# A change to a kernel

A Trainium2 kernel in Tile for eight cores. Each change is traced through the code before it is run; then its result is given, and at the end why.

## The inputs

From the reference program:

~~~python
D_MODEL = 1024
BATCH = 1
SEQ = 128
DEPTH = 2
DEC_BATCH = 1
DEC_SEQ = 256
PAST_LEN = 128
GRID_W = 64
N_MIXERS = 2
N_CONV_LAYERS = (DEPTH + 1) // 2
N_MLA_LAYERS = DEPTH // 2
N_MOD = 6
CONV_WIDTH = 31
CONV_PAD = CONV_WIDTH // 2
N_HEADS = 16
QK_NOPE_DIM = 128
ROPE_DIM = 64
QK_HEAD_DIM = QK_NOPE_DIM + ROPE_DIM
V_HEAD_DIM = 128
Q_LORA_RANK = 512
KV_LORA_RANK = 256
AXIS_ROPE_DIM = ROPE_DIM // 2
ROPE_BASE = 10000.0
Q_BLOCK = 128
D_FF = 2816
N_EXPERTS = 8
TOP_K = 2
D_FF_EXPERT = 1536
EPS = 1e-6
F32 = jnp.float32
kernel_name = 'hybrid_conv_mla_diffusion_step'
_drawn_inputs = setup_float32
def setup_float32(seed: int = 0) -> dict:
    key = jax.random.key(0)
    ks = iter(jax.random.split(key, 48))
    D = D_MODEL
    NC = N_CONV_LAYERS
    NM = N_MLA_LAYERS
    def w(shape, fan_in, mult=1.0):
        return jax.random.normal(next(ks), shape, F32) * (mult * fan_in ** -0.5)
    def gain(shape):
        return 1.0 + 0.1 * jax.random.normal(next(ks), shape, F32)
    def bias(shape):
        return 0.02 * jax.random.normal(next(ks), shape, F32)
    def nrm(shape):
        return jax.random.normal(next(ks), shape, F32)
    return {
        'x_prompt': nrm((BATCH, SEQ, D)),
        'x_sample': nrm((DEC_BATCH, DEC_SEQ, D)),
        'c': nrm((DEC_BATCH, D)),
        'cache_ckv': nrm((DEC_BATCH, NM, PAST_LEN, KV_LORA_RANK)),
        'cache_krope': nrm((DEC_BATCH, NM, PAST_LEN, ROPE_DIM)),
        'c_ctx': nrm((D,)),
        'ada_w': w((DEPTH, D, N_MOD * D), D, 0.5),
        'ada_b': bias((DEPTH, N_MOD * D)),
        'norm1_g': gain((DEPTH, D)),
        'norm2_g': gain((DEPTH, D)),
        'conv_pw1': w((NC, D, 2 * D), D),
        'conv_dw': w((NC, CONV_WIDTH, D), CONV_WIDTH),
        'conv_dw_b': bias((NC, D)),
        'conv_ln_g': gain((NC, D)),
        'conv_ln_b': bias((NC, D)),
        'conv_pw2': w((NC, D, D), D),
        'ffn_w1': w((NC, D, D_FF), D),
        'ffn_w3': w((NC, D, D_FF), D),
        'ffn_w2': w((NC, D_FF, D), D_FF),
        'mla_wdq': w((NM, D, Q_LORA_RANK), D),
        'mla_q_norm_g': gain((NM, Q_LORA_RANK)),
        'mla_wuq': w((NM, Q_LORA_RANK, N_HEADS * QK_HEAD_DIM), Q_LORA_RANK),
        'mla_wdkv': w((NM, D, KV_LORA_RANK + ROPE_DIM), D),
        'mla_kv_norm_g': gain((NM, KV_LORA_RANK)),
        'mla_wukv': w((NM, KV_LORA_RANK, N_HEADS * (QK_NOPE_DIM + V_HEAD_DIM)), KV_LORA_RANK),
        'mla_q_qk_g': gain((NM, QK_HEAD_DIM)),
        'mla_k_qk_g': gain((NM, QK_HEAD_DIM)),
        'mla_wo': w((NM, N_HEADS * V_HEAD_DIM, D), N_HEADS * V_HEAD_DIM),
        'moe_router': w((NM, D, N_EXPERTS), D),
        'moe_w1': w((NM, N_EXPERTS, D, D_FF_EXPERT), D),
        'moe_w3': w((NM, N_EXPERTS, D, D_FF_EXPERT), D),
        'moe_w2': w((NM, N_EXPERTS, D_FF_EXPERT, D), D_FF_EXPERT),
    }
def setup_float32(seed=0):
    import zlib
    import numpy as np
    out = dict(_drawn_inputs(seed))
    spreads = {}
    factors = {'cache_ckv': 3.126,
     'cache_krope': 4.005,
     'conv_dw_b': 3.602,
     'conv_ln_b': 5.497,
     'mla_q_norm_g': 5.183,
     'mla_q_qk_g': 4.236,
     'mla_k_qk_g': 7.446}
    for name, (base, spread) in spreads.items():
        noise = np.random.default_rng([zlib.crc32(name.encode()), seed]).standard_normal(out[name].shape)
        drawn = base * np.exp(spread * noise) if base else spread * noise
        out[name] = __import__('jax').numpy.asarray(drawn.astype(out[name].dtype))
    for name, factor in factors.items():
        out[name] = (out[name] * factor).astype(out[name].dtype)
    return out
def setup_inputs():
    return {k: jnp.asarray(v).astype(jnp.bfloat16) for k, v in setup_float32(0).items()}
~~~

## The kernel

This version passes the check below. Parts that the changes do not touch are left out, as marked.

~~~python
import numpy as np
import concourse.bass as bass
import concourse.tile as tile
from concourse import mybir
A = mybir.AluOpType
AF = mybir.ActivationFunctionType
AX = mybir.AxisListType
BF = mybir.dt.bfloat16
FH = mybir.dt.float16
F32 = mybir.dt.float32
F32R = mybir.dt.float32r
I32 = mybir.dt.int32
U32 = mybir.dt.uint32
RG = [list(range(8))]
ALL = ("core_a", "core_b", "hbm")
EPS = 1e-6
MAGIC = float(0x5F3759DF)
def input_shard_spec():
    return {
        "c": (None, ALL),
        "c_ctx": (ALL,),
        "ada_w": (None, ALL, None),
# ... lines 23 to 34 left out
def _consts():
# ... lines 36 to 45 left out
    C = np.ones((64, 384), np.float32)
    S = np.zeros((64, 384), np.float32)
# ... lines 48 to 55 left out
    C = np.concatenate([C, C], 0)
    S = np.concatenate([S, S], 0)
# ... lines 58 to 70 left out
def kernel(tc: tile.TileContext, ins: dict, outs: list) -> None:
    nc = tc.nc
    V, S, G, T = nc.vector, nc.scalar, nc.gpsimd, nc.tensor
# ... lines 74 to 78 left out
    def dep(inst, after):
        if after is not None:
            tc.add_manual_dep(inst.ins, after.ins.name,
                              mybir.DependencyInfo(mybir.DependencyClass.Sync, mybir.DependencyReason.DATA),
                              reason="gate")
        return inst
    with tc.sbuf_pool(name="w", bufs=1) as wp, tc.sbuf_pool(name="act", bufs=1) as ap, \
            tc.psum_pool(name="psa", bufs=4) as pa, tc.psum_pool(name="psb", bufs=2) as pb, \
            tc.psum_pool(name="pst", bufs=2) as pt:
        def big(name, shape, dt=BF):
            half = shape[1] * (shape[2] if len(shape) > 3 else 1) * shape[-1] <= 1536
            return ap.tile(shape, dt, name=name, tag="bigh" if half else "big6", bufs=4 if half else 2)
        def mmp(name, shape=(128, 384), dt=F32):
            return pa.tile(list(shape), dt, name=name, tag="mm")
        def stp(name, shape=(128, 48), dt=F32):
            return pb.tile(list(shape), dt, name=name, tag="st")
        def tpp(name, shape, dt=BF):
            return pt.tile(list(shape), dt, name=name, tag="tp")
        def hdt(name, dt=BF):
            return ap.tile([128, 512], dt, name=name, tag="hd", bufs=12)
        def xch(pairs, pat, kind="repeat"):
            with tc.collective(replica_groups=RG, shared_outs=[d for d, _ in pairs], sems=len(pairs)) as cc:
                incs = [cc.remote_dma_broadcast_einops(d, s_, remote_sem=r, **{kind: pat})
                        for (d, s_), r in zip(pairs, cc.sems)]
                for (d, _), r, inc in zip(pairs, cc.sems, incs):
                    cc.wait_inc(r, inc, acquire=[d])
        def ag(dst, src, pat):
            with tc.collective(replica_groups=RG, shared_outs=[dst], sems=1) as cc:
                (r,) = cc.sems
                inc = cc.remote_dma_broadcast_einops(dst, src, remote_sem=r, repeat=pat)
                cc.wait_inc(r, inc, acquire=[dst])
        def a2a(dst, src, pat="R p S f -> S p R f"):
            with tc.collective(replica_groups=RG, shared_outs=[dst], sems=1) as cc:
                (r,) = cc.sems
                inc = cc.remote_dma_broadcast_einops(dst, src, remote_sem=r, rearrange=pat)
                cc.wait_inc(r, inc, acquire=[dst])
        def bc(ap_, n):
            return ap_.unsqueeze(2).broadcast_to([ap_.shape[0], ap_.shape[1], n])
        def bmid(ap_, n):
            return ap_.unsqueeze(1).broadcast_to([ap_.shape[0], n, ap_.shape[1]])
        ident = wp.tile([128, 128], BF, name="ident")
        cond = wp.tile([128, 2], BF, name="cond")
        nc.sync.dma_start(out=cond[:, 0:1], in_=ins["c_ctx"][:].unsqueeze(1))
        nc.sync.dma_start(out=cond[:, 1:2], in_=ins["c"][0, :].unsqueeze(1))
        adapw = wp.tile([128, 4096], BF, name="adapw", tag="sh_f")
        ada0 = adapw[:, 0:2048]
        pw1 = adapw[:, 2048:4096].rearrange("p (k n) -> p k n", k=8)
        nc.sync.dma_start(out=ada0, in_=ins["ada_w"][0, :, 0:2048])
        nc.sync.dma_start(out=ident[:], in_=cid_d[:, :])
        v2 = wp.tile([128, 128], BF, name="v2")
# ... lines 129 to 134 left out
        v1 = wp.tile([128, 128], BF, name="v1")
# ... lines 136 to 138 left out
        v3 = wp.tile([32, 128], BF, name="v3")
        row = lambda t, k: ins[t][0, :].rearrange("(m p) -> m p", p=128)
        def const(name, val, rows=128, shape=(128, 128)):
            t = wp.tile(list(shape), BF, name=name)
            V.memset(t[:], val)
            return t
        dmy = wp.tile([128, 4], F32, name="dmy")
        V.memset(dmy[:], 1.0)
        epsb = wp.tile([128, 2], F32, name="epsb")
# ... lines 148 to 150 left out
        u = wp.tile([128, 432], BF, name="u")
# ... lines 152 to 160 left out
        identh = wp.tile([128, 128], FH, name="identh")
        V.tensor_copy(identh[:], ident[:])
        def warm(n, src=None, after=None):
            ps = stp("warm", (128, 512))
            src = wrm[:, 0:512] if src is None else src
            cols = src.free_size()
            for _ in range(n):
                dep(T.matmul(ps[:, 0:cols], lhsT=wrm[0:src.shape[0], 0:128], rhs=src, start=True, stop=True), after)
        def table(fn, src):
            if fn == AF.Abs_reciprocal_sqrt:
                S.activation(dmy[0:src.shape[0], 0:1], src, fn, scale=0.0, bias=dmy[0:src.shape[0], 1:2])
            else:
                S.activation(dmy[0:src.shape[0], 0:1], src, fn, scale=0.0)
        ARS = AF.Abs_reciprocal_sqrt
        def rsq_act(out, v, scale, eps=0):
            return S.activation(out, v, ARS, bias=epsb[0:v.shape[0], eps:eps + 1], scale=scale)
        def rsqrt(name, v, n, eng=V):
            y = ap.tile([128, n], F32, name="ry" + name, tag="ry", bufs=2)
            t = ap.tile([128, n], F32, name="rt" + name, tag="rt", bufs=2)
            eng.tensor_scalar(y[:].bitcast(I32), v.bitcast(I32), -0.5, MAGIC, A.mult, A.add)
            for _ in range(2):
                eng.tensor_tensor(t[:], y[:], y[:], A.mult)
                eng.scalar_tensor_tensor(t[:], t[:], -0.5, v, A.mult, A.mult)
                eng.scalar_tensor_tensor(y[:], t[:], 1.5, y[:], A.add, A.mult)
            return y
        table(AF.Tanh, dmy[:, 1:2])
        th = wp.tile([128, 2], F32, name="cth")
        S.activation(th[:], cond[:], AF.Tanh, scale=0.5)
        cs = wp.tile([128, 2], BF, name="cs")
        V.scalar_tensor_tensor(th[:], th[:], 1.0, cond[:], A.add, A.mult)
        V.tensor_scalar(cs[:], th[:], 0.5, None, A.mult)
        table(ARS, th[:, 0:1])
        warm(6)
        pse = stp("pse", (128, 16, 2))
        for m in range(16):
            T.matmul(pse[:, m, :], lhsT=ada0[:, 128 * m:128 * m + 128], rhs=cs[:], start=True, stop=True)
        pe = wp.tile([128, 32], F32, name="pe")
        pe_i = V.tensor_copy(pe[:], pse[:].rearrange("p m c -> p (m c)"))
        me8 = wp.tile([128, 8, 32], F32, name="me8")
        ag(me8[:], pe[:], "R p f -> S p R f")
        vT = wp.tile([128, 3, 128], F32, name="vT")
# ... lines 202 to 206 left out
        dwh = wp.tile([128, 31], F32, name="dwh")
        V.tensor_scalar(dwh[:], dwT, 0.5, None, A.mult)
        diag = wp.tile([128, 31, 128], BF, name="diag", tag="sh_c")
        def mkdiag(eng, k):
            return eng.tensor_scalar(diag[:, k, :], ident[:], dwT[:, k:k + 1], 0.5, A.mult, A.mult)
        ss = wp.tile([128, 3], F32, name="ss")
        junk = ap.tile([128, 1024], BF, name="junk", tag="xt")
        junk2 = wp.tile([128, 1024], BF, name="junk2", tag="sh_e")
# ... lines 215 to 218 left out
        dep(nc.sync.dma_start(out=pw1[:, :, 128:256], in_=pw1v[:, :, bass.ds(pid * 128 + 1024, 128)]), pe_i)
        rx = wp.tile([128, 3], F32, name="rx")
        rsq_act(rx[:], ss[:], 1.0 / 1024)
        table(AF.Tanh, rx[:, 0:1])
        dgx = wp.tile([128, 3, 128], FH, name="dgx")
        for t in range(3):
            V.tensor_scalar(dgx[:, t, :], ident[:], rx[:, t:t + 1], None, A.mult)
        dep(nc.sync.dma_start(out=pw1[:, :, 0:128], in_=pw1v[:, :, bass.ds(pid * 128, 128)]), pe_i)
# ... lines 227 to 232 left out
        for t in range(3):
            warm(3 if t < 2 else 2, xn[:, t, 0:512])
        mode = wp.tile([128, 16, 2], F32, name="mode")
        red = V.tensor_reduce(mode[:], me8[:].rearrange("p r (m c) -> p m c r", c=2), AX.X, A.add)
        V.tensor_tensor(mode[:], mode[:], bc(adab[:, 0:16], 2), A.add)
        g1e = wp.tile([128, 8, 2], F32, name="g1e")
        V.scalar_tensor_tensor(g1e[:], mode[:, 8:16, :], 1.0, bc(n1g(0), 2), A.add, A.mult)
        pw2t = [wp.tile([128, 4, 1024], BF, name="pw2%d" % i, tag=("sh_b", "sh_a1")[i]) for i in range(2)]
        pw2v = ins["conv_pw2"][0, :, :].rearrange("(k p) n -> p k n", p=128)
        adaLa = wp.tile([128, 4096], BF, name="adaLa", tag="sh_a0")
        dep(nc.gpsimd.dma_start(out=v3[4:12, :], in_=row("conv_ln_g", 8)), red)
        dep(nc.gpsimd.dma_start(out=v3[12:20, :], in_=row("conv_ln_b", 8)), red)
        dep(nc.gpsimd.dma_start(out=v3[20:24, :], in_=row("mla_q_norm_g", 4)), red)
        dep(nc.gpsimd.dma_start(out=v3[24:26, :], in_=row("mla_kv_norm_g", 2)), red)
        for i, nm_ in enumerate(("mla_q_qk_g", "mla_k_qk_g")):
            dep(nc.gpsimd.dma_start(out=v3[2 + i:3 + i, :], in_=ins[nm_][:, 0:128]), red)
            dep(nc.gpsimd.dma_start(out=v3[i:i + 1, 0:64], in_=ins[nm_][:, 128:192]), red)
        xo = wp.tile([48, 1024], BF, name="xo")
        dep(nc.sync.dma_start(out=xo[0:16, :], in_=ins["x_prompt"][0, bass.ds(pid * 16, 16), :]), red)
        for t in range(2):
            dep(nc.sync.dma_start(out=xo[16 + 16 * t:32 + 16 * t, :], in_=ins["x_sample"][0, bass.ds(pid * 16 + 128 * t, 16), :]), red)
        ropeO = wp.tile([128, 2, 32], BF, name="ropeO")
        dep(nc.sync.dma_start(out=ropeO[:].rearrange("p a b -> p (a b)"), in_=own_d[bass.ds(pid * 128, 128), :]), red)
        cck = wp.tile([128, 320], BF, name="cck")
        dep(nc.sync.dma_start(out=cck[:, 0:256], in_=ins["cache_ckv"][0, 0, :, :]), red)
        dep(nc.sync.dma_start(out=cck[:, 256:320], in_=ins["cache_krope"][0, 0, :, :]), red)
        rw = wp.tile([128, 8, 8], BF, name="rw")
        dep(nc.sync.dma_start(out=rw[:], in_=ins["moe_router"][0, :, :].rearrange("(k p) e -> p k e", p=128)), red)
        dep(nc.sync.dma_start(out=adaLa[:], in_=ins["ada_w"][0, :, 2048:6144]), red)
        for q in range(4):
            dep(nc.sync.dma_start(out=pw2t[q // 2][:, 2 * (q % 2):2 * (q % 2) + 2, :], in_=pw2v[:, 2 * q:2 * q + 2, :]), red)
        kc = wp.tile([128, 128 + 768 + 8 + 128], BF, name="kc")
        perm = kc[:, 0:128]
        ropeC = kc[:, 128:512]
        ropeS = kc[:, 512:896]
        hmask = kc[:, 896:904]
        tri = kc[:, 904:1032]
        adaLr = [adaLa]
        adaL = lambda m: adaLa[:, 128 * m:128 * m + 128] if m < 32 else adaLr[1][:, 128 * m - 4096:128 * m - 3968]
        hT = big("hT", [128, 8, 384], FH)
        psg = mmp("psg")
        psa_ = mmp("psa_")
        def xtr(k):
            t_ = (tpp, stp, mmp)[k % 3]("xtp", (128, 384), F32)
            for t in range(3):
                T.matmul(t_[:, 128 * t:128 * t + 128], lhsT=xn[:, t, 128 * k:128 * k + 128], rhs=dgx[:, t, :], start=True, stop=True)
            for c, (lo, hi) in enumerate(((0, 128), (128, 384))):
                if (c == 0) != (k in (2, 5)):
                    S.activation(hT[:, k, lo:hi], t_[:, lo:hi], AF.Identity, bias=mode[:, k, c:c + 1], scale=g1e[:, k, c:c + 1])
                else:
                    V.tensor_scalar(hT[:, k, lo:hi], t_[:, lo:hi], g1e[:, k, c:c + 1], mode[:, k, c:c + 1], A.mult, A.add)
        def pwm(k):
            T.matmul(psg[:], lhsT=pw1[:, k, 128:256], rhs=hT[:, k, :], start=(k == 0), stop=(k == 7))
            T.matmul(psa_[:], lhsT=pw1[:, k, 0:128], rhs=hT[:, k, :], start=(k == 0), stop=(k == 7))
        for k in range(8):
            xtr(k)
            if k >= 2:
                pwm(k - 2)
        for k in range(0, 18):
            mkdiag(G, k)
        pwm(6)
        pwm(7)
        sg = ap.tile([128, 384], F32, name="sg", tag="f15", bufs=7)
        S.activation(sg[:], psg[:], AF.Tanh, scale=0.5)
        table(ARS, sg[:, 0:1])
        V.scalar_tensor_tensor(u[:, 15:143], sg[:, 0:128], 1.0, psa_[:, 0:128], A.add, A.mult)
        u_i = V.scalar_tensor_tensor(u[:, 158:414], sg[:, 128:384], 1.0, psa_[:, 128:384], A.add, A.mult)
        NPE = 24
        for k in range(18, NPE):
            dep(mkdiag(V, k), u_i)
        acc = ap.tile([128, 400], F32, name="acc", tag="xt")
        for k in range(NPE, 31):
            uk = u[:, k:k + 399]
            if k == NPE:
                V.tensor_scalar(acc[:, 0:399], uk, dwh[:, k:k + 1], dwb, A.mult, A.add)
            else:
                dv_i = V.scalar_tensor_tensor(acc[:, 0:399], uk, dwh[:, k:k + 1], acc[:, 0:399], A.mult, A.add)
        psc = mmp("psc", (128, 400))
        for k in range(NPE):
            cv_i = T.matmul(psc[:, 0:399], lhsT=diag[:, k, :], rhs=u[:, k:k + 399], start=(k == 0), stop=(k == NPE - 1))
        cu = wp.tile([128, 8, 48], BF, name="cu")
        V.tensor_tensor(cu[:, :, 0:16], psc[:, 0:128].rearrange("p (r j) -> p r j", r=8),
# ... lines 315 to 319 left out
        rwf = wp.tile([128, 8, 8], F32, name="rwf")
        G.tensor_copy(rwf[:], rw[:])
        U = wp.tile([128, 8, 48], BF, name="U")
        def late(nm, m0, n, after=None):
            psl = pb.tile([128, n, 2], F32, name="psl" + nm, tag="st")
            for m in range(n):
                dep(T.matmul(psl[:, m, :], lhsT=adaL(m0 + m), rhs=cs[:], start=True, stop=True), after)
            pl = wp.tile([128, 2 * n], F32, name="pl" + nm)
            ml8 = wp.tile([128, 8, 2 * n], F32, name="ml8" + nm, tag="ml8")
            ml = wp.tile([128, n, 2], F32, name="modl" + nm)
            return psl, pl, ml8, ml
        def late_copy(psl, pl, after):
            return dep(V.tensor_copy(pl[:], psl[:].rearrange("p m c -> p (m c)")), after)
        a2a(U[:], cu[:])
        warm(3, cu[:].rearrange("p r j -> p (r j)"))
        pslA, plA, ml8A, mlA = late("a", 0, 32, cu_i)
        x0 = wp.tile([128, 8, 48], F32, name="x0", tag="xres", bufs=2)
# ... lines 337 to 341 left out
        for k in range(8):
            mm0 = T.matmul(psm[:], lhsT=onesD[:], rhs=U[:, k, :], start=(k == 0), stop=(k == 7))
        tp = tpp("vtp", (128, 32))
        dep(T.transpose(tp[:], v3[:], ident[0:32, 0:32]), mm0)
        S.copy(vT[:, 2, 0:32], tp[:])
        lng = vT[:, 2, 4:12]
        lnb = vT[:, 2, 12:20]
        gqk = wp.tile([128, 1], F32, name="gqk")
# ... lines 350 to 352 left out
        qkng = vT[:, 2, 20:26]
        late_copy(pslA, plA, mm0)
        ag(ml8A[:], plA[:], "R p f -> S p R f")
        warm(5, None, mm0)
        fw13 = wp.tile([128, 2, 8, 352], BF, name="fw13", tag="sh_d")
        fw1, fw3 = fw13[:, 0], fw13[:, 1]
        fw2 = wp.tile([128, 3, 1024], BF, name="fw2", tag="sh_e")
        dep(nc.sync.dma_start(out=fw1, in_=ins["ffn_w1"][0, :, :].rearrange("(k p) n -> p k n", p=128)), mm0)
        dep(nc.sync.dma_start(out=kc[:], in_=call_d[:, :]), mm0)
        wdkv = wp.tile([128, 8, 320], BF, name="wdkv")
        mean = ap.tile([128, 48], F32, name="mean")
        S.copy(mean[:], psm[:])
        xc = ap.tile([128, 8, 48], F32, name="xc", tag="f15", bufs=7)
        xc_i = V.tensor_tensor(xc[:], U[:], bmid(mean[:], 8), A.subtract)
        sq = ap.tile([128, 8, 48], BF, name="sq", tag="sq", bufs=2)
        S.activation(sq[:], xc[:], AF.Square)
        psv = stp("psv")
        for k in range(8):
            T.matmul(psv[:], lhsT=onesD[:], rhs=sq[:, k, :], start=(k == 0), stop=(k == 7))
        warm(3, sq[:].rearrange("p k j -> p (k j)"))
        xg = ap.tile([128, 8, 48], F32, name="xg", tag="f15", bufs=7)
        xg_i = G.tensor_tensor(xg[:], xc[:], bc(lng, 48), A.mult)
        rs = ap.tile([128, 48], F32, name="rsln", tag="rs", bufs=2)
        rsq_act(rs[:], psv[:], 1.0)
        table(AF.Tanh, rs[:, 0:1])
        xg1_i = V.tensor_tensor(xg[:], xg[:], bmid(rs[:], 8), A.mult)
        warm(4, None, xg1_i)
        dep(nc.sync.dma_start(out=fw3, in_=ins["ffn_w3"][0, :, :].rearrange("(k p) n -> p k n", p=128)), xg1_i)
        dep(nc.sync.dma_start(out=fw2[:, 0:2, :], in_=ins["ffn_w2"][0, 0:256, :].rearrange("(k p) n -> p k n", p=128)), xg1_i)
        dep(nc.sync.dma_start(out=fw2[0:96, 2, :], in_=ins["ffn_w2"][0, 256:352, :]), xg1_i)
        dep(nc.sync.dma_start(out=wdkv[:], in_=ins["mla_wdkv"][0, :, :].rearrange("(k p) n -> p k n", p=128)), xg1_i)
        xg2_i = V.tensor_tensor(xg[:], xg[:], bc(lnb, 48), A.add)
        dep(V.tensor_reduce(mlA[:], ml8A[:].rearrange("p r (m c) -> p m c r", c=2), AX.X, A.add), xg2_i)
        tl = ap.tile([128, 8, 48], F32, name="tl", tag="f15", bufs=7)
        warm(2, None, xg2_i)
        tl_i = S.activation(tl[:], xg[:], AF.Tanh, scale=0.5)
        table(ARS, tl[:, 0, 0:1])
        su = ap.tile([128, 8, 48], FH, name="su")
        su_i = V.scalar_tensor_tensor(su[:], tl[:], 1.0, xg[:], A.add, A.mult)
        def expand(name, src, eng=G, after=None):
            e = wp.tile([128, 8, 48], BF, name=name)
            f = eng.copy if eng is S else eng.tensor_copy
            dep(f(e[:, :, 0:16], bc(src[:, :, 0], 16)), after)
            dep(f(e[:, :, 16:48], bc(src[:, :, 1], 32)), after)
            return e
        def small(name, src, g=None, mul=None):
            s = wp.tile([128, 8, 2], F32, name=name)
            if g is not None:
                V.scalar_tensor_tensor(s[:], src, 1.0, bc(g, 2), A.add, A.mult)
            else:
                V.tensor_scalar(s[:], src, mul, None, A.mult)
            return s
# ... lines 405 to 410 left out
        for m in range(8):
            for k in range(8):
                T.matmul(pso[:, m, :], lhsT=pw2t[k // 4][:, k % 4, 128 * m:128 * m + 128], rhs=su[:, k, :],
                         start=(k == 0), stop=(k == 7))
        def residual(name, ps, gate, xin, dt=F32):
            x = wp.tile([128, 8, 48], F32, name=name, tag="xres", bufs=2)
            t = ap.tile([128, 8, 48], F32, name="rt_" + name, tag="f15", bufs=7)
            sq = ap.tile([128, 8, 48], BF, name="sq" + name, tag="sq", bufs=2)
            for hf in range(2):
                s_ = slice(4 * hf, 4 * hf + 4)
                r_i = V.tensor_tensor(t[:, s_, :], ps[:, s_, :], gate[:, s_, :], A.mult)
                if hf == 0:
                    warm(3, None, r_i)
                V.tensor_tensor(x[:, s_, :], t[:, s_, :], xin[:, s_, :], A.add)
                S.activation(sq[:, s_, :], x[:, s_, :], AF.Square)
            sqs[name] = sq
            return x
        sqs = {}
        def rms_mod(name, xname, x, eG, eS, dts, wn=0, nxt=None):
            sq = sqs[xname]
            ps = stp("rms" + name)
            for k in range(8):
                T.matmul(ps[:], lhsT=onesD[:], rhs=sq[:, k, :], start=(k == 0), stop=(k == 7))
            if wn:
                warm(wn, sq[:].rearrange("p k j -> p (k j)"))
            xg = ap.tile([128, 8, 48], F32, name="xg" + name, tag="f15", bufs=7)
            V.tensor_tensor(xg[:], x[:], eG[:], A.mult)
            rs = ap.tile([128, 48], F32, name="rs" + name, tag="rs", bufs=2)
            rsq_act(rs[:], ps[:], 1.0)
            if nxt is not None:
                table(nxt, rs[:, 0:1])
            res = [ap.tile([128, 8, 48], dt, name="h%d" % i + name, tag="h%d" % i, bufs=1) for i, dt in enumerate(dts)]
            for hf in range(2):
                s_ = slice(4 * hf, 4 * hf + 4)
                V.tensor_tensor(xg[:, s_, :], xg[:, s_, :], bmid(rs[:], 4), A.mult)
                V.tensor_tensor(res[0][:, s_, :], xg[:, s_, :], eS[:, s_, :], A.add)
            for h in res[1:]:
                V.tensor_tensor(h[:], xg[:], eS[:], A.add)
            return res
        def agh(nm, src):
            hs = [big(nm + str(i), [128, 8, 4, 48], FH) for i in range(2)]
            xch([(hs[i][:].rearrange("p r k j -> p r (k j)"),
                  src[:, 4 * i:4 * i + 4, :].rearrange("p k j -> p (k j)")) for i in range(2)], "R p f -> S p R f")
            return lambda k: hs[k // 4][:, :, k % 4, :].rearrange("p r (t j) -> p t r j", t=3)
# ... lines 455 to 457 left out
        def ffn(Hin, w1s, w3s, mts, tag, first=None, nxt=None):
            hid = []
            for (lo, n) in mts:
# ... lines 461 to 468 left out
                t1 = ap.tile([128, 384], F32, name="t1" + tag, tag="f15", bufs=7)
                S.activation(t1[0:n, :], pA[0:n, :], AF.Tanh, scale=0.5)
                t2 = ap.tile([128, 384], F32, name="t2" + tag, tag="f15", bufs=7)
# ... lines 472 to 478 left out
        def rowout(name, nk, w2s, hids, evac=None, wn=0, mid=None):
            P = [big(name + str(i), [128, 8, 4, 48]) for i in range(2)]
# ... lines 481 to 494 left out
        def exsum(name, P, wn=0, mid=None):
            R = [big("R" + name + str(i), [128, 8, 4, 48]) for i in range(2)]
# ... lines 497 to 500 left out
            if wn:
                warm(wn, P[1][:, :, 3, :])
            ps = mmp("sum" + name, (128, 8, 48))
            for hf in range(2):
                for r in range(8):
                    last = T.matmul(ps[:, 4 * hf:4 * hf + 4, :].rearrange("p k j -> p (k j)"), lhsT=ident[:],
                                    rhs=R[hf][:, r, :, :].rearrange("p k j -> p (k j)"), start=(r == 0), stop=(r == 7))
            return ps, last
        po_last = {}
        MT = [(0, 128), (128, 128), (256, 96)]
        g_ffn = []
        warm(7, h2[:].rearrange("p k j -> p (k j)"))
        hid = ffn(Hf, lambda k, lo, n: fw1[:, k, lo:lo + n], lambda k, lo, n: fw3[:, k, lo:lo + n], MT, "f", g_ffn, ARS)
        adaLb = wp.tile([128, 6144], BF, name="adaLb", tag="sh_a1")
        adaLr.append(adaLb)
        g0 = g_ffn[0]
        wkrd = ap.tile([128, 8, 2, 64], BF, name="wkrd", tag="xt")
        for i in range(2):
            dep(G.tensor_copy(wkrd[:, :, i, :], wdkv[:, :, 256:320]), g0)
        dep(nc.sync.dma_start(out=adaLb[:, 0:3072], in_=ins["ada_w"][1, :, 0:3072]), g0)
        dep(nc.sync.dma_start(out=adaLb[:, 3072:6144], in_=ins["ada_w"][1, :, 3072:6144]), g0)
        wdq = wp.tile([128, 8, 512], BF, name="wdq", tag="sh_f")
        wdqv = ins["mla_wdq"][0, :, :].rearrange("(k p) n -> p k n", p=128)
        dep(nc.sync.dma_start(out=wdq[:, 0:4, :], in_=wdqv[:, 0:4, :]), g0)
        dep(nc.sync.dma_start(out=wdq[:, 4:8, :], in_=wdqv[:, 4:8, :]), g0)
        wukv = wp.tile([128, 2, 512], BF, name="wukv")
        wuq = wp.tile([128, 4, 384], BF, name="wuq")
        wo = wp.tile([128, 2, 1024], BF, name="wo")
        dep(nc.sync.dma_start(out=wukv[:], in_=ins["mla_wukv"][0, :, :].rearrange("(k p) n -> p k n", p=128)), g0)
        dep(nc.sync.dma_start(out=wuq[:], in_=ins["mla_wuq"][0, :, :].rearrange("(k p) n -> p k n", p=128)), g0)
        wqrd = wp.tile([128, 4, 2, 64], BF, name="wqrd")
        ksz = lambda i: 96 if i == 2 else 128
        pslB, plB, ml8B, _ = late("b", 32, 16)
        V.tensor_copy(plB[:], pslB[:].rearrange("p m c -> p (m c)"))
        ag(ml8B[:], plB[:], "R p f -> S p R f")
        mlB = wp.tile([128, 48, 2], F32, name="modlb")
        def modred(ml8, lo, hi, after=None):
            dep(V.tensor_reduce(mlB[:, lo:hi, :], ml8[:].rearrange("p r (m c) -> p m c r", c=2), AX.X, A.add), after)
            V.tensor_tensor(mlB[:, lo:hi, :], mlB[:, lo:hi, :], bc(adab[:, 48 + lo:48 + hi], 2), A.add)
        modred(ml8B, 0, 16)
# ... lines 541 to 543 left out
        ml8C = wp.tile([128, 8, 64], F32, name="ml8c", tag="ml8")
        plC = wp.tile([128, 64], F32, name="plc")
        def mods1():
            psl = stp("pslc", (128, 32, 2))
            for m in range(32):
                dep(T.matmul(psl[:, m, :], lhsT=adaL(48 + m), rhs=cs[:], start=True, stop=True), po_last["F"])
            V.tensor_copy(plC[:], psl[:].rearrange("p m c -> p (m c)"))
        psx, lastf = rowout("F", 3, lambda i, m: fw2[0:ksz(i), i, 128 * m:128 * m + 128],
                            lambda i: hid[i][0:ksz(i), 0:384], wn=2, mid=mods1)
        ag(ml8C[:], plC[:], "R p f -> S p R f")
        x2 = residual("x2", psx[:], eg2_0, x1)
        dep(nc.sync.dma_start(out=wo[:], in_=ins["mla_wo"][0, :, :].rearrange("(k p) n -> p k n", p=128)), lastf)
        moew = {}
        for nm, tags in (("moe_w1", ("sh_d", "sh_c")), ("moe_w3", ("sh_e", "sh_b"))):
            moew[nm] = [wp.tile([128, 4, 1536], BF, name=nm + str(hf), tag=tags[hf]) for hf in range(2)]
        def moe_load(nm, q, gate):
            v = ins[nm][0, 0, :, :].rearrange("(k p) n -> p k n", p=128)
            dep(nc.sync.dma_start(out=moew[nm][q // 2][:, 2 * (q % 2):2 * (q % 2) + 2, :], in_=v[:, 2 * q:2 * q + 2, :]), gate)
        moe_load("moe_w1", 0, lastf)
        moe_load("moe_w1", 1, lastf)
        (h3,) = rms_mod("b", "x2", x2, eG1_1, eS1_1, [FH], 6)
        psq = mmp("psq", (128, 7, 48))
        for m in (4, 5, 6, 0, 1, 2, 3):
            for k in range(8):
                if m < 4:
                    lh = wdq[:, k, 128 * m:128 * m + 128]
                elif m < 6:
                    lh = wdkv[:, k, 128 * (m - 4):128 * (m - 4) + 128]
                else:
                    lh = wkrd[:, k, :, :].rearrange("p a b -> p (a b)")
                T.matmul(psq[:, m, :], lhsT=lh, rhs=h3[:, k, :], start=(k == 0), stop=(k == 7))
        sqc = ap.tile([128, 6, 48], BF, name="sqc")
# ... lines 576 to 581 left out
        krg = ap.tile([128, 48], FH, name="krg")
# ... lines 583 to 585 left out
        rq = ap.tile([128, 2, 48], F32, name="rq")
        rsq_act(rq[:], psr[:], 1.0)
        cqr = ap.tile([128, 6, 48], F32, name="cqr")
        V.tensor_tensor(cqr[:], psq[:, 0:6, :], bc(qkng, 48), A.mult)
        CS = ap.tile([128, 8, 48], FH, name="CS")
        V.tensor_tensor(CS[:, 4:6, :], cqr[:, 4:6, :], bmid(rq[:, 1, :], 2), A.mult)
        S.copy(CS[:, 6, :], psq[:, 6, :])
        kt1 = ap.tile([128, 48], F32, name="kt1")
        kt2 = ap.tile([128, 48], F32, name="kt2")
# ... lines 595 to 597 left out
        V.tensor_tensor(CS[:, 7, 16:48], kt1[:, 0:32], kt2[:, 0:32], A.add)
        cs_i = V.tensor_tensor(CS[:, 0:4, :], cqr[:, 0:4, :], bmid(rq[:, 0, :], 4), A.mult)
        Cq, Ck = [big(n_, [128, 8, 4, 48], FH) for n_ in ("Cq", "Ck")]
        xch([(d[:].rearrange("p r k j -> p r (k j)"), CS[:, lo:lo + 4, :].rearrange("p k j -> p (k j)"))
# ... lines 602 to 604 left out
        ccT = wp.tile([128, 3, 128], BF, name="ccT")
        tp = tpp("cctp", (128, 3, 128))
        for i in range(2):
            dep(T.transpose(tp[:, i, :], cck[:, 128 * i:128 * i + 128], ident[:]), g0)
        ckd = wp.tile([128, 2, 64], BF, name="ckd")
        dep(V.tensor_copy(ckd[:], cck[:, 256:320].unsqueeze(1).broadcast_to([128, 2, 64])), g0)
        T.transpose(tp[:, 2, :], ckd[:].rearrange("p a b -> p (a b)"), ident[:])
        V.tensor_copy(ccT[:], tp[:])
        for i in range(2):
            V.tensor_copy(wqrd[:, :, i, :], wuq[:, :, 192 * i + 128:192 * i + 192])
        KR = wp.tile([128, 512], FH, name="KR")
        V.tensor_scalar(KR[:, 384:512], ccT[:, 2, :], gkr, None, A.mult)
        sqk = [hdt("sqk%d" % i) for i in range(3)]
        kqN = wp.tile([128, 1792], FH, name="kqN", tag="sh_f")
# ... lines 619 to 621 left out
        for h in range(2):
            ps = mmp("kcp", (128, 128))
            for k in range(2):
                dep(T.matmul(ps[:], lhsT=wukv[:, k, 256 * h:256 * h + 128], rhs=ccT[:, k, :], start=(k == 0), stop=(k == 1)), pr_i)
            dep(V.tensor_copy(kN[h][:, 384:512], ps[:]), cs_i)
            dep(S.activation(sqk[h][:, 384:512], ps[:], AF.Square), cs_i)
        vS = ap.tile([128, 4, 256], FH, name="vS", tag="vS")
        def vcol(k):
            return wukv[:, k, :].rearrange("p (h x) -> p h x", h=2)[:, :, 128:256]
        psvc = mmp("psvc", (128, 2, 128))
        for k in range(2):
            dep(T.matmul(psvc[:], lhsT=ccT[:, k, :], rhs=vcol(k), start=(k == 0), stop=(k == 1)), pr_i)
        dep(V.tensor_copy(vS[:, 3, :], psvc[:].rearrange("p h x -> p (h x)")), cs_i)
        warm(8, CS[:].rearrange("p k j -> p (k j)"))
        sl = [slice(0, 128), slice(128, 256), slice(256, 384), slice(384, 512)]
        Cv = lambda k: (Cq if k < 4 else Ck)[:, :, k % 4, :].rearrange("p r (t j) -> p t r j", t=3)
        def mm2(ps, lh, k0, nk):
            for k in range(nk):
                i = T.matmul(ps[:], lhsT=lh(k), rhs=Cv(k0 + k), start=(k == 0), stop=(k == nk - 1))
            return i
        g_att = None
        Cr = ap.tile([128, 3, 384], FH, name="Cr")
# ... lines 644 to 649 left out
        for h in range(2):
            i = mm2(psk[h], lambda k: wukv[:, k, 256 * h:256 * h + 128], 4, 2)
            g_att = g_att or i
            S.activation(sqk[h][:, 0:384], psk[h][:], AF.Square)
# ... lines 654 to 656 left out
        qrg = ap.tile([128, 384], FH, name="qrg", tag="f15", bufs=7)
# ... lines 658 to 661 left out
        qt1 = ap.tile([128, 384], F32, name="qt1", tag="f15", bufs=7)
        qt2 = ap.tile([128, 384], F32, name="qt2", tag="f15", bufs=7)
# ... lines 664 to 666 left out
        for h in range(2):
            ps = mmp("qp")
            mm2(ps, lambda k: wuq[:, k, 192 * h:192 * h + 128], 0, 4)
            S.activation(sqq[h][:, 0:384], ps[:], AF.Square)
            psqn.append(ps)
        V.tensor_tensor(qt2[:], psw[:], ropeS, A.mult)
        qR_i = V.tensor_tensor(qR[:, 0:384], qt1[:], qt2[:], A.add)
        for h in range(2):
            qN_i = dep(V.tensor_scalar(qN[h], psqn[h][:], gqk[:], None, A.mult), qR_i)
        for q in range(2, 4):
            moe_load("moe_w1", q, g_att)
        for q in range(4):
            moe_load("moe_w3", q, g_att)
        mw2t = [wp.tile([128, 6, 1024], BF, name="mw2" + str(i), tag="sh_a" + str(i)) for i in range(2)]
        mw2v = ins["moe_w2"][0, 0, :, :].rearrange("(k p) n -> p k n", p=128)
        rkB = ap.tile([128, 2, 512], F32, name="rkB")
# ... lines 683 to 693 left out
        rqs = ap.tile([128, 6], F32, name="rqs")
# ... lines 695 to 700 left out
        io = wp.tile([48, 8], F32, name="io")
        G.iota(io[:], [[1, 8]], 0, 0, allow_small_or_imprecise_dtypes=True)
        iot = wp.tile([128, 256], BF, name="iot")
        G.iota(iot[:], [[1, 256]], 1, 0, allow_small_or_imprecise_dtypes=True)
        O = ap.tile([128, 2, 8, 48], FH, name="O")
        qh = [(qt, h) for qt in range(3) for h in range(2)]
        pps, mxs, nn = [], [], []
        for qt, h in qh:
# ... lines 709 to 717 left out
            sc = ap.tile([128, 384], F32, name="sc", tag="f15", bufs=7)
            mx = ap.tile([128, 4], F32, name="mx", tag="mx", bufs=6)
# ... lines 720 to 727 left out
        for t in range(3):
# ... lines 729 to 731 left out
            dep(V.tensor_copy(vS[:, t, :], ps[:].rearrange("p h x -> p (h x)")), qN_i if t < 2 else mx_i)
        warm(7, None, sc_i)
        pSs, dqs = [], []
        for i_, (qt, h) in enumerate(qh):
            mx = mxs[i_]
            V.reciprocal(mx[:, 3:4], mx[:, 2:3])
            dq = ap.tile([128, 128], FH, name="dq", tag="dq", bufs=6)
            dq_i = V.tensor_scalar(dq[:], ident[:], mx[:, 3:4], None, A.mult)
            dqs.append(dq)
        for i_, (qt, h) in enumerate(qh):
# ... lines 742 to 750 left out
            pSs.append(pS)
        warm(4, None, pT_i)
        table(ARS, pS[:, 0:1])
        for i_, (qt, h) in enumerate(qh):
# ... lines 755 to 762 left out
        S2r = ap.tile([48, 1024], FH, name="S2r", tag="vS")
        for hf in range(2):
            tp = tpp("s2tp", (48, 4, 128))
            for k in range(4):
                dep(T.transpose(tp[:, k, :], eS2_1[:, 4 * hf + k, :], ident[:]), po_last["W"])
            (S.copy if hf else V.tensor_copy)(S2r[:, 512 * hf:512 * hf + 512], tp[:].rearrange("p k d -> p (k d)"))
        psB = stp("psB", (48, 8))
        for k in range(8):
            dep(T.matmul(psB[:], lhsT=eS2_1[:, k, :], rhs=rw[:, k, :], start=(k == 0), stop=(k == 7)), po_last["W"])
        lgS = ap.tile([48, 8], F32, name="lgS")
        V.tensor_copy(lgS[:], psB[:])
        x3 = residual("x3", psx3[:], eg1_1, x2)
        sq = sqs["x3"]
        psc_ = stp("rms4", (48, 1))
        for k in range(8):
            T.matmul(psc_[:], lhsT=sq[:, k, :], rhs=onesD[:, 0:1], start=(k == 0), stop=(k == 7))
        xg = ap.tile([128, 8, 48], F32, name="xg4", tag="f15", bufs=7)
        xgh = ap.tile([128, 8, 48], FH, name="xgh", tag="h0")
        psl_ = mmp("pslg", (48, 8))
        tph = [tpp("tph", (48, 4, 128), FH) for _ in range(2)]
        for hf in range(2):
            s_ = slice(4 * hf, 4 * hf + 4)
            V.tensor_tensor(xg[:, s_, :], x3[:, s_, :], eG2_1[:, s_, :], A.mult)
            S.copy(xgh[:, s_, :], xg[:, s_, :])
        rs = ap.tile([48, 1], F32, name="rs4")
        rsq_act(rs[:], psc_[:], 1.0)
        table(AF.Exp, rs[:, 0:1])
        for hf in range(2):
            for k in range(4 * hf, 4 * hf + 4):
                T.matmul(psl_[:], lhsT=xg[:, k, :], rhs=rwf[:, k, :], start=(k == 0), stop=(k == 7))
            for k in range(4):
                tlast = T.transpose(tph[hf][:, k, :], xgh[:, 4 * hf + k, :], identh[:])
        h4t = ap.tile([48, 1024], FH, name="h4t", tag="xt")
        def h4half(hf):
            c_ = slice(512 * hf, 512 * hf + 512)
            return V.scalar_tensor_tensor(h4t[:, c_], tph[hf][:].rearrange("p k d -> p (k d)"), rs[:, 0:1], S2r[:, c_], A.mult, A.add)
        h4half(0)
        lg = ap.tile([48, 8], F32, name="lg")
        V.scalar_tensor_tensor(lg[:], psl_[:], rs[:, 0:1], lgS[:], A.mult, A.add)
        m8 = ap.tile([48, 8], F32, name="m8")
        V.max(m8[:], lg[:])
        nm = ap.tile([48, 4], F32, name="nm")
        nm_i = V.tensor_scalar(nm[:, 0:1], m8[:, 0:1], -1.0, None, A.mult)
        ex = ap.tile([48, 8], F32, name="ex")
        S.activation(nm[:, 1:2], m8[:, 1:2], AF.Exp, bias=nm[:, 0:1])
        ex_i = S.activation(ex[:], lg[:], AF.Exp, bias=nm[:, 0:1])
        i8 = ap.tile([48, 8], U32, name="i8")
        V.max_index(i8[:], m8[:], lg[:])
        dep(h4half(1), nm_i)
        i8f = ap.tile([48, 2], F32, name="i8f")
        V.tensor_copy(i8f[:], i8[:, 0:2])
        mk = ap.tile([48, 8], F32, name="mk")
# ... lines 815 to 820 left out
        gt = ap.tile([128, 3], F32, name="gt")
# ... lines 822 to 830 left out
        table(AF.Tanh, gt[:, 0:1])
        warm(8, None, tlast)
        warm(4, xk[:, 0, 0:512])
        mm_ = ap.tile([128, 4], BF, name="mm_")
# ... lines 835 to 840 left out
        cnt = ap.tile([1, 1], I32, name="cnt")
        V.tensor_copy(cnt[:], pp4[0:1, 3:4])
        g_xk = T.matmul(stp("gx", (1, 128))[:], lhsT=xk[:, 0, 1023:1024], rhs=wrm[:, 0:128], start=True, stop=True)
        for c in range(3):
            tp = tpp("otp", (128, 128), FH)
            dep(T.transpose(tp[:], Cr[:, c, 0:128], identh[:]), tlast)
            oc = ap.tile([128, 128], BF, name="oc", tag="oc", bufs=3)
# ... lines 848 to 852 left out
        posm = ap.tile([128, 3], F32, name="posm")
# ... lines 854 to 856 left out
        sel = ap.tile([128, 3, 256], BF, name="sel", tag="sel")
        selg = ap.tile([128, 3, 256], FH, name="selg", tag="selg")
# ... lines 859 to 866 left out
        MP = [big("M%d" % i, [128, 8, 4, 48]) for i in range(2)]
# ... lines 868 to 871 left out
        def sparse(CAP):
# ... lines 873 to 881 left out
            for i in range(12):
# ... lines 883 to 886 left out
                t1 = ap.tile([128, CAP], F32, name="mt1", tag="f15", bufs=7)
                S.activation(t1[:], ps[:, 0, :], AF.Tanh, scale=0.5)
                t2 = ap.tile([128, CAP], F32, name="mt2", tag="f15", bufs=7)
# ... lines 890 to 896 left out
            for ci, (c0, cn) in enumerate(cts):
# ... lines 898 to 900 left out
                st = ap.tile([128, 384], FH, name="selT%d" % ci, tag="selT%d" % ci)
# ... lines 902 to 906 left out
            if c1:
                y1t = ap.tile([128, 2, 512], BF, name="y1t", tag="vS")
                if c1 < 128:
                    G.memset(y1t[:], 0.0)
                ydt = ap.tile([128, 8, c1], BF, name="ydt", tag="xt")
# ... lines 912 to 917 left out
            def ytok(half):
                ps = mmp("yt", (128, 512))
                for i in range(12):
                    T.matmul(ps[:], lhsT=hs[i][:, 0:128], rhs=mW2(i, 512 * half, 512), start=(i == 0), stop=(i == 11))
                y = ap.tile([128, 512], BF, name="yS", tag="yS0", bufs=2)
                V.tensor_copy(y[:, 0:256], ps[:, 0:256])
                S.copy(y[:, 256:512], ps[:, 256:512])
                ys[half][0] = y
# ... lines 926 to 941 left out
        PAD = 24
        def dense():
            gB = ap.tile([128, 384], F32, name="gB", tag="f15", bufs=7)
            ps = mmp("gB")
            for t in range(3):
                dg = ap.tile([128, 128], FH, name="dgg", tag="dq", bufs=6)
# ... lines 948 to 950 left out
            HF = big("HF", [128, 8, 384], FH)
# ... lines 952 to 963 left out
        def choose(caps):
            if len(caps) == 1:
                sparse(caps[0]) if caps[0] else dense()
                return
            h = len(caps) // 2
            with tc.If(n_tok <= caps[h - 1]) as cmp:
                choose(caps[:h])
            with cmp.Else():
                choose(caps[h:])
        choose([176, 256, 0])
        xalls = wp.tile([128, 24, 128], BF, name="xalls", tag="sh_b")
        RM = [big("RM%d" % i, [128, 8, 4, 48]) for i in range(2)]
# ... lines 976 to 981 left out
        def esum(i):
# ... lines 983 to 990 left out
            t = ap.tile([128, 4, 48], F32, name="rt4", tag="rt4", bufs=2)
            V.tensor_tensor(t[:, 0:nk, :], psy[:], eg2_1[:, s_, :], A.mult)
            xb = ap.tile([128, 4, 48], BF, name="xb", tag="xb", bufs=3)
# ... lines 994 to 996 left out
        def etrans(i):
            hf, lo, hi = pieces[i]
            nk = hi - lo
            tpo = tpp("tpo", (48, nk, 128))
            for k in range(nk):
                i_ = dep(T.transpose(tpo[:, k, :], xbs[i][:, k, :], ident[:]), prev)
            xt = ap.tile([48, 128 * nk], BF, name="xtk", tag="xtk%d" % lo)
            (V.tensor_copy if lo == 4 else S.copy)(xt[:], tpo[:].rearrange("p k d -> p (k d)"))
            xts.append(xt)
            return i_
# ... lines 1007 to 1019 left out
~~~

## The check

Each version is built for the chip and then run in the instruction-level simulator with its race detector on. The run must end, and the outputs must be finite and agree with the reference within bounds. A version can fail by a data race, a semaphore race, a deadlock, NaN or inf, wrong values, a read of memory that it has not written, or a refusal by the build. The simulator fills memory that was never written with NaN and refuses most reads of bytes that still belong to an earlier tile. Tile gives a tile its slot at its first write; tiles of one tag take their slots in the order in which the code first writes them, while other ready work may be reordered; a deadlock over slots is found when the kernel is built.

## Change 1, to the kernel above

~~~diff
--- before.py
+++ after.py
@@ -247,6 +247,7 @@
         for i, nm_ in enumerate(("mla_q_qk_g", "mla_k_qk_g")):
             dep(nc.gpsimd.dma_start(out=v3[2 + i:3 + i, :], in_=ins[nm_][:, 0:128]), red)
             dep(nc.gpsimd.dma_start(out=v3[i:i + 1, 0:64], in_=ins[nm_][:, 128:192]), red)
+        dep(nc.sync.dma_start(out=adaLa[:], in_=ins["ada_w"][0, :, 2048:6144]), red)
         xo = wp.tile([48, 1024], BF, name="xo")
         dep(nc.sync.dma_start(out=xo[0:16, :], in_=ins["x_prompt"][0, bass.ds(pid * 16, 16), :]), red)
         for t in range(2):
@@ -258,9 +259,10 @@
         dep(nc.sync.dma_start(out=cck[:, 256:320], in_=ins["cache_krope"][0, 0, :, :]), red)
         rw = wp.tile([128, 8, 8], BF, name="rw")
         dep(nc.sync.dma_start(out=rw[:], in_=ins["moe_router"][0, :, :].rearrange("(k p) e -> p k e", p=128)), red)
-        dep(nc.sync.dma_start(out=adaLa[:], in_=ins["ada_w"][0, :, 2048:6144]), red)
-        for q in range(4):
-            dep(nc.sync.dma_start(out=pw2t[q // 2][:, 2 * (q % 2):2 * (q % 2) + 2, :], in_=pw2v[:, 2 * q:2 * q + 2, :]), red)
+        def pw2_load(q, after):
+            dep(nc.sync.dma_start(out=pw2t[q // 2][:, 2 * (q % 2):2 * (q % 2) + 2, :], in_=pw2v[:, 2 * q:2 * q + 2, :]), after)
+        for q in range(3):
+            pw2_load(q, red)
         kc = wp.tile([128, 128 + 768 + 8 + 128], BF, name="kc")
         perm = kc[:, 0:128]
         ropeC = kc[:, 128:512]
@@ -281,25 +283,30 @@
                     S.activation(hT[:, k, lo:hi], t_[:, lo:hi], AF.Identity, bias=mode[:, k, c:c + 1], scale=g1e[:, k, c:c + 1])
                 else:
                     V.tensor_scalar(hT[:, k, lo:hi], t_[:, lo:hi], g1e[:, k, c:c + 1], mode[:, k, c:c + 1], A.mult, A.add)
-        def pwm(k):
+        def pwg(k):
             T.matmul(psg[:], lhsT=pw1[:, k, 128:256], rhs=hT[:, k, :], start=(k == 0), stop=(k == 7))
+        def pwa(k):
             T.matmul(psa_[:], lhsT=pw1[:, k, 0:128], rhs=hT[:, k, :], start=(k == 0), stop=(k == 7))
         for k in range(8):
             xtr(k)
             if k >= 2:
-                pwm(k - 2)
-        for k in range(0, 18):
+                pwg(k - 2)
+            if k >= 5:
+                pwa(k - 5)
+        for k in range(0, 22):
             mkdiag(G, k)
-        pwm(6)
-        pwm(7)
+        pwa(3)
+        pwg(6)
+        pwa(4)
+        pwg(7)
+        for k in (5, 6, 7):
+            pwa(k)
         sg = ap.tile([128, 384], F32, name="sg", tag="f15", bufs=7)
         S.activation(sg[:], psg[:], AF.Tanh, scale=0.5)
         table(ARS, sg[:, 0:1])
         V.scalar_tensor_tensor(u[:, 15:143], sg[:, 0:128], 1.0, psa_[:, 0:128], A.add, A.mult)
         u_i = V.scalar_tensor_tensor(u[:, 158:414], sg[:, 128:384], 1.0, psa_[:, 128:384], A.add, A.mult)
-        NPE = 24
-        for k in range(18, NPE):
-            dep(mkdiag(V, k), u_i)
+        NPE = 22
         acc = ap.tile([128, 400], F32, name="acc", tag="xt")
         for k in range(NPE, 31):
             uk = u[:, k:k + 399]
@@ -353,10 +360,11 @@
         qkng = vT[:, 2, 20:26]
         late_copy(pslA, plA, mm0)
         ag(ml8A[:], plA[:], "R p f -> S p R f")
-        warm(5, None, mm0)
+        warm(2, None, mm0)
         fw13 = wp.tile([128, 2, 8, 352], BF, name="fw13", tag="sh_d")
         fw1, fw3 = fw13[:, 0], fw13[:, 1]
         fw2 = wp.tile([128, 3, 1024], BF, name="fw2", tag="sh_e")
+        pw2_load(3, mm0)
         dep(nc.sync.dma_start(out=fw1, in_=ins["ffn_w1"][0, :, :].rearrange("(k p) n -> p k n", p=128)), mm0)
         dep(nc.sync.dma_start(out=kc[:], in_=call_d[:, :]), mm0)
         wdkv = wp.tile([128, 8, 320], BF, name="wdkv")
@@ -369,7 +377,7 @@
         psv = stp("psv")
         for k in range(8):
             T.matmul(psv[:], lhsT=onesD[:], rhs=sq[:, k, :], start=(k == 0), stop=(k == 7))
-        warm(3, sq[:].rearrange("p k j -> p (k j)"))
+        warm(4, sq[:].rearrange("p k j -> p (k j)"))
         xg = ap.tile([128, 8, 48], F32, name="xg", tag="f15", bufs=7)
         xg_i = G.tensor_tensor(xg[:], xc[:], bc(lng, 48), A.mult)
         rs = ap.tile([128, 48], F32, name="rsln", tag="rs", bufs=2)
@@ -380,7 +388,6 @@
         dep(nc.sync.dma_start(out=fw3, in_=ins["ffn_w3"][0, :, :].rearrange("(k p) n -> p k n", p=128)), xg1_i)
         dep(nc.sync.dma_start(out=fw2[:, 0:2, :], in_=ins["ffn_w2"][0, 0:256, :].rearrange("(k p) n -> p k n", p=128)), xg1_i)
         dep(nc.sync.dma_start(out=fw2[0:96, 2, :], in_=ins["ffn_w2"][0, 256:352, :]), xg1_i)
-        dep(nc.sync.dma_start(out=wdkv[:], in_=ins["mla_wdkv"][0, :, :].rearrange("(k p) n -> p k n", p=128)), xg1_i)
         xg2_i = V.tensor_tensor(xg[:], xg[:], bc(lnb, 48), A.add)
         dep(V.tensor_reduce(mlA[:], ml8A[:].rearrange("p r (m c) -> p m c r", c=2), AX.X, A.add), xg2_i)
         tl = ap.tile([128, 8, 48], F32, name="tl", tag="f15", bufs=7)
@@ -442,8 +449,10 @@
             res = [ap.tile([128, 8, 48], dt, name="h%d" % i + name, tag="h%d" % i, bufs=1) for i, dt in enumerate(dts)]
             for hf in range(2):
                 s_ = slice(4 * hf, 4 * hf + 4)
-                V.tensor_tensor(xg[:, s_, :], xg[:, s_, :], bmid(rs[:], 4), A.mult)
-                V.tensor_tensor(res[0][:, s_, :], xg[:, s_, :], eS[:, s_, :], A.add)
+                g_i = V.tensor_tensor(xg[:, s_, :], xg[:, s_, :], bmid(rs[:], 4), A.mult)
+                if hf:
+                    dep(g_i, h_i)
+                h_i = V.tensor_tensor(res[0][:, s_, :], xg[:, s_, :], eS[:, s_, :], A.add)
             for h in res[1:]:
                 V.tensor_tensor(h[:], xg[:], eS[:], A.add)
             return res
@@ -514,20 +523,19 @@
         adaLb = wp.tile([128, 6144], BF, name="adaLb", tag="sh_a1")
         adaLr.append(adaLb)
         g0 = g_ffn[0]
-        wkrd = ap.tile([128, 8, 2, 64], BF, name="wkrd", tag="xt")
-        for i in range(2):
-            dep(G.tensor_copy(wkrd[:, :, i, :], wdkv[:, :, 256:320]), g0)
         dep(nc.sync.dma_start(out=adaLb[:, 0:3072], in_=ins["ada_w"][1, :, 0:3072]), g0)
-        dep(nc.sync.dma_start(out=adaLb[:, 3072:6144], in_=ins["ada_w"][1, :, 3072:6144]), g0)
+        dep(nc.sync.dma_start(out=wdkv[:], in_=ins["mla_wdkv"][0, :, :].rearrange("(k p) n -> p k n", p=128)), g0)
         wdq = wp.tile([128, 8, 512], BF, name="wdq", tag="sh_f")
         wdqv = ins["mla_wdq"][0, :, :].rearrange("(k p) n -> p k n", p=128)
         dep(nc.sync.dma_start(out=wdq[:, 0:4, :], in_=wdqv[:, 0:4, :]), g0)
         dep(nc.sync.dma_start(out=wdq[:, 4:8, :], in_=wdqv[:, 4:8, :]), g0)
+        dep(nc.sync.dma_start(out=adaLb[:, 3072:6144], in_=ins["ada_w"][1, :, 3072:6144]), g0)
+        wkrd = ap.tile([128, 8, 2, 64], BF, name="wkrd", tag="xt")
+        for i in range(2):
+            dep(G.tensor_copy(wkrd[:, :, i, :], wdkv[:, :, 256:320]), g0)
         wukv = wp.tile([128, 2, 512], BF, name="wukv")
         wuq = wp.tile([128, 4, 384], BF, name="wuq")
         wo = wp.tile([128, 2, 1024], BF, name="wo")
-        dep(nc.sync.dma_start(out=wukv[:], in_=ins["mla_wukv"][0, :, :].rearrange("(k p) n -> p k n", p=128)), g0)
-        dep(nc.sync.dma_start(out=wuq[:], in_=ins["mla_wuq"][0, :, :].rearrange("(k p) n -> p k n", p=128)), g0)
         wqrd = wp.tile([128, 4, 2, 64], BF, name="wqrd")
         ksz = lambda i: 96 if i == 2 else 128
         pslB, plB, ml8B, _ = late("b", 32, 16)
@@ -552,6 +560,8 @@
                             lambda i: hid[i][0:ksz(i), 0:384], wn=2, mid=mods1)
         ag(ml8C[:], plC[:], "R p f -> S p R f")
         x2 = residual("x2", psx[:], eg2_0, x1)
+        dep(nc.sync.dma_start(out=wukv[:], in_=ins["mla_wukv"][0, :, :].rearrange("(k p) n -> p k n", p=128)), lastf)
+        dep(nc.sync.dma_start(out=wuq[:], in_=ins["mla_wuq"][0, :, :].rearrange("(k p) n -> p k n", p=128)), lastf)
         dep(nc.sync.dma_start(out=wo[:], in_=ins["mla_wo"][0, :, :].rearrange("(k p) n -> p k n", p=128)), lastf)
         moew = {}
         for nm, tags in (("moe_w1", ("sh_d", "sh_c")), ("moe_w3", ("sh_e", "sh_b"))):
@@ -560,7 +570,6 @@
             v = ins[nm][0, 0, :, :].rearrange("(k p) n -> p k n", p=128)
             dep(nc.sync.dma_start(out=moew[nm][q // 2][:, 2 * (q % 2):2 * (q % 2) + 2, :], in_=v[:, 2 * q:2 * q + 2, :]), gate)
         moe_load("moe_w1", 0, lastf)
-        moe_load("moe_w1", 1, lastf)
         (h3,) = rms_mod("b", "x2", x2, eG1_1, eS1_1, [FH], 6)
         psq = mmp("psq", (128, 7, 48))
         for m in (4, 5, 6, 0, 1, 2, 3):
@@ -673,7 +682,7 @@
         qR_i = V.tensor_tensor(qR[:, 0:384], qt1[:], qt2[:], A.add)
         for h in range(2):
             qN_i = dep(V.tensor_scalar(qN[h], psqn[h][:], gqk[:], None, A.mult), qR_i)
-        for q in range(2, 4):
+        for q in range(1, 4):
             moe_load("moe_w1", q, g_att)
         for q in range(4):
             moe_load("moe_w3", q, g_att)
~~~

### Trace

1. The hunks, in order.
   - The `adaLa` load (tag `sh_a0`) moves ahead of `xo`, still gated by `red`.
   - `pw2_load` replaces the loop. q = 0..2 stay on `red` and q = 3 moves to `mm0` (`pw2t[1]`, tag `sh_a1`).
   - `pwm` splits into `pwg` (`psg`) and `pwa` (`psa_`), both of PSUM tag `mm`, with a new interleave.
   - `mkdiag(G, k)` covers 22 taps, the V taps go, and `NPE` is 22.
   - Warm counts change: 5 to 2, and 3 to 4.
   - The `wdkv` load leaves `xg1_i` for `g0`. `wkrd` (tag `xt`) moves below it, and the second half of `adaLb` moves behind `wdq`.
   - `rms_mod` gains `dep(g_i, h_i)`.
   - The `wukv` and `wuq` loads move to `lastf`.
   - `moe_w1` q = 1 moves to `g_att`.

2. `adaLa`: is the tile or anything it needs undefined at the new place? `adaLa = wp.tile(... tag="sh_a0")` stands above the `v3` loads, and `red` is above that. Its printed successor in the tag is `mw2t[0]`, far below. Its first read is `late("a", 0, 32, cu_i)`, where m = 0..31 takes columns 0..4095. The one DMA writes all 4096, so those bytes are covered.

3. `pw2t`: the call q = 3 writes `pw2t[1][:, 2:4, :]`. The trips are q=0 to [0][0:2], q=1 to [0][2:4], q=2 to [1][0:2], q=3 to [1][2:4], so all eight k-blocks are written. The readers are the `pso` matmuls, which use `pw2t[k // 4][:, k % 4, ...]` and come after q = 3 in the code.
   Could the slot of `pw2t[1]` pass to `adaLb` (same tag `sh_a1`) between q = 2 and q = 3? The tile's release depends on every accessor, including q = 3 and the `pso` reads, and `adaLb` is first written later in the code. `mm0` is the last trip of the `psm` loop and exists before the call. Its inputs are `onesD` and `U`; neither needs `pw2t`, so no cycle forms.

4. The accumulation groups. The trips are:
   - k=2: xtr(2), pwg(0).
   - k=3: xtr(3), pwg(1).
   - k=4: xtr(4), pwg(2).
   - k=5: xtr(5), pwg(3), pwa(0).
   - k=6: xtr(6), pwg(4), pwa(1).
   - k=7: xtr(7), pwg(5), pwa(2).
   - Tail: pwa(3), pwg(6), pwa(4), pwg(7), pwa(5), pwa(6), pwa(7).
   
   `psg` receives 0..7 once each and `psa_` receives 0..7 once each, so `start` comes first and `stop` last in both.
   Do the interleaved groups clear each other's bits? A first matmul clears the whole bank × quadrants, as the Trainium skill's PSUM page states. `psg` and `psa_` are separate live tiles of 384 fp32 (1536 bytes) each, padded to one bank each. The clears stay apart.

5. Slots of `mm` with `bufs=4`. First writes were formerly xtp(k=2), `psg`, `psa_`, xtp(k=5). They are now xtp(2), `psg`, xtp(5), `psa_`. Can `psa_` wait for a slot that needs `psa_` itself? These four fill four slots. Any earlier user would have to be in left-out lines; the printed ones here do not depend on `psa_`. xtp(2) is freed by its ACT/V evacuation, which needs only `mode` and `g1e`. `psc` comes next and can take xtp(2)'s slot. No circular wait.
   Every hT block is written before its matmul: `pwa(2)` at trip 7 reads block 2, written at trip 2. `psa_` is read only by the two `u` instructions, after `pwa(7)` in the code. `sg` reads `psg` after `pwg(7)`.

6. The convolution taps. G now writes `diag[:, 0..21, :]`, and the matmuls run `range(NPE)`, 0..21, so `diag[:, 21]` is written and `diag[:, 22]` is never read.
   V runs k = 22..30. The first trip has k == NPE and initialises `acc` with `dwh[:, 22:23]` and `dwb`; the last uses `dwh[:, 30:31]`, inside [128, 31]. That is 22 + 9 = 31 taps with the bias added once. The last read of `u` ends at 30 + 399 = 429, under 432. Both paths carry the factor 0.5.
   Is `mkdiag` on G legal for k = 18..21? `ident`, `diag` and `dwT` (whose defining line is left out, with `vT` an SBUF tile) are the operands G already takes for k = 0..17, and none is printed as PSUM. The removed gate on `u_i` only placed V work; matmul k still waits on the write of `diag[:, k]`.

7. The warm matmuls write a `warm` tile of tag `st`. The calls remain one tile each; only the repeat inside changes. With `start=True, stop=True` throughout, nothing is accumulated. `warm(2, None, mm0)` reads `wrm[:, 0:512]`; `warm(4, ...)` reads `sq`, already written.

8. `rms_mod`: is `h_i` unbound on the first use? At hf = 0, `if hf` is false and `h_i` is then assigned; at hf = 1 the edge goes to the hf = 0 instruction. Both instructions are on V, the earlier preceding in the code. `h_i` waits for `xg` and for `eS`, whose producers are traced before the later `g_i`, so none can depend on it. The trailing `for h in res[1:]` uses another name. The arithmetic is unaltered.

9. `wdkv` and `wkrd`: does any read now come before the load? The new code order is `adaLb` first half, `wdkv` load, two `wdq` loads, `adaLb` second half, then `G.tensor_copy(wkrd[:, :, i, :], wdkv[:, :, 256:320])`. The printed readers are that copy and the `psq` matmuls, both below the DMA, so each gets a tracked dependency.
   Could the SP queue block in a ring? `adaLb` waits for `g0` and for the last `pso` read of `pw2t[1]`; `wdq` waits for the `adapw` reads, ending at `pwa(7)`. Those precede `g0`'s FFN inputs and need no later DMA. `wkrd` keeps its place in `xt` after `junk` and `acc`, before `h4t`.

10. `adaLb` second half. `late("b", 32, 16)` reads columns 0..2047, inside the first half. `mods1` uses m = 48..79, columns 2048..6143, and follows both writes in the code. Its result does not gate anything the second load awaits: `wdq` needs nothing from `mods1`. `lastf` comes after, so no ring.

11. `wukv`, `wuq`: who reads before `lastf`? The tiles are still created above. The printed readers are the `wqrd` copies, the `kcp` and `psvc` matmuls and `mm2`, all below the x2 residual. `lastf` comes back from `rowout`, partly left out, but is bound one line above the residual and is already the gate of `wo`. Its inputs `fw2`, `hid` and `ident` use neither tensor.

12. `moe_w1`: q = 0 still makes the first write of `moew["moe_w1"][0]` (`sh_d`, after `fw13`). `range(1, 4)` adds q = 1 at `g_att`, giving [0][2:4], then [1][0:2] and [1][2:4]. The experts' reads come after in the code. `sh_c` follows `diag`, whose last reader is matmul 21. `g_att` depends on `wukv` and `Ck`, not on the expert weights.

13. Space: no tile is added or enlarged, so no SBUF or PSUM total changes. No new semaphore is written by hand; each new gate is a dependency on an earlier instruction.

14. Weighing. Every moved load still precedes its printed readers in the code and keeps its slot order; the one reordered tag, `mm`, fits four slots. The riskiest new access is the read of `wdkv` by `G.tensor_copy(wkrd...)`, closed by the `wdkv` load standing above it on `g0`; next is the late q = 3 write of `pw2t[1]`, closed by its place before `pso`. The forecast is a pass.

Verdict before the run: it passes the check (chance of passing: 91 in 100).

### Result

The version passed the check.

## Why change 1 passed

A near version read memory that it had not written, or went out of bounds:

~~~text
concourse.bass_interp.WorkerFailure: Worker process crashed during simulation: 1 (exit code 1), 3 (exit code 1), 4 (exit code 1), 5 (exit code 1), 6 (exit code 1), 7 (exit code 1), 8 (exit code 1)
Worker 1 raised RuntimeError: Attempt to read data for sbuf tensor wdkv_476 (id: 58) accessed memory that's uninitialized
(The other workers' errors are in this exception's `raised`, and on stderr.)
~~~

From that version to this one:

~~~diff
--- before.py
+++ after.py
@@ -524,7 +524,4 @@
         adaLr.append(adaLb)
         g0 = g_ffn[0]
-        wkrd = ap.tile([128, 8, 2, 64], BF, name="wkrd", tag="xt")
-        for i in range(2):
-            dep(G.tensor_copy(wkrd[:, :, i, :], wdkv[:, :, 256:320]), g0)
         dep(nc.sync.dma_start(out=adaLb[:, 0:3072], in_=ins["ada_w"][1, :, 0:3072]), g0)
         dep(nc.sync.dma_start(out=wdkv[:], in_=ins["mla_wdkv"][0, :, :].rearrange("(k p) n -> p k n", p=128)), g0)
@@ -534,4 +531,7 @@
         dep(nc.sync.dma_start(out=wdq[:, 4:8, :], in_=wdqv[:, 4:8, :]), g0)
         dep(nc.sync.dma_start(out=adaLb[:, 3072:6144], in_=ins["ada_w"][1, :, 3072:6144]), g0)
+        wkrd = ap.tile([128, 8, 2, 64], BF, name="wkrd", tag="xt")
+        for i in range(2):
+            dep(G.tensor_copy(wkrd[:, :, i, :], wdkv[:, :, 256:320]), g0)
         wukv = wp.tile([128, 2, 512], BF, name="wukv")
         wuq = wp.tile([128, 4, 384], BF, name="wuq")
~~~

The place most easily broken is the read of `wdkv` by `G.tensor_copy(wkrd[:, :, i, :], wdkv[:, :, 256:320])`. The change takes the `wdkv` load away from the `xg1_i` gate and issues it under `g0`, so the only write of that tile now stands far lower in the code than before.

The dependency of a reader on a writer comes from the tile's access history in the order of the code; the gate `g0` is shared by the load and the copies and orders neither against the other. In this version the line `dep(nc.sync.dma_start(out=wdkv[:], ...), g0)` stands above the `wkrd` loop, so the copies wait for the DMA, and so do the `psq` matmuls.

The near version had the same load but left the `wkrd` loop above it. Its copies then had no earlier writer to wait for, and the run stopped with `Attempt to read data for sbuf tensor wdkv_476 (id: 58) accessed memory that's uninitialized`. The message names the tensor and not the reading instruction; the copies are the reader, since the version that passed differs only in that the `wkrd` lines stand below the load. In the kernel before the change, the load on `xg1_i` stood well above the copies.

On a chip. No chip run of this version is shown, and a pass in the simulator leaves that open.

The trace in hindsight. Step 9 decided it: the `wkrd` copies stand below the `wdkv` load, "so each gets a tracked dependency", and step 14 named that read as the riskiest. One detail is false: step 11 has `lastf` bound one line above the residual, but the line `ag(ml8C[:], plC[:], "R p f -> S p R f")` stands between them; nothing turns on it, since `lastf` is still bound before the moved loads. Recounted: 22 + 9 = 31 taps, the last read of `u` ends at 429 of 432, `psg` and `psa_` each take blocks 0 to 7 once, and `late("b", 32, 16)` reads columns 0 to 2047. The pass also settles the doubts over the `mm` slots and over the late q = 3 load of `pw2t[1]`. Step 6 (the definition of `dwT`), step 5 (earlier users of `mm`) and step 11 (the inside of `rowout`) rested partly on left-out lines.

To carry over. When a load is moved down to a later gate, check that every reader of the tile still stands below the load in the code; a gate shared by load and reader does not order the two.
